# A change to a kernel

A Trainium2 kernel in Tile. Each change is traced through the code before it is run; then its result is given, and at the end why.

## The inputs

From the reference program:

~~~python
D_MODEL = 1024
BATCH = 1
SEQ = 128
DEPTH = 2
DEC_BATCH = 1
DEC_SEQ = 512
PAST_LEN = 128
GRID_W = 64
CHUNK = 64
H_A = 4
DK_A = 128
DV_A = 128
D_A = H_A * DV_A
H_B = 4
DK_B = 128
DV_B = 128
D_B = H_B * DV_B
D_MIX = D_A + D_B
D_FF = 2816
ROPE_BASE = 10000.0
EPS = 1e-6
GATE_FLOOR = 1e-12
IN_SIZES = [H_A * DK_A, H_A * DK_A, H_A * DK_A, D_A, D_A, H_B * DK_B, H_B * DK_B, D_B, D_B]
IN_OFFSETS = [int(v) for v in np.cumsum(IN_SIZES)[:-1]]
D_IN = int(sum(IN_SIZES))
kernel_name = "hybrid_hgrn2_retention_diffusion_step"
_drawn_inputs = setup_inputs
def setup_inputs(seed: int = 0) -> dict:
    key = jax.random.key(seed)
    ks = jax.random.split(key, 20)
    nrm = lambda k, shape, s: jax.random.normal(k, shape, jnp.float32) * s
    base_logit = jnp.log(2.0 ** (5.0 + jnp.arange(H_B, dtype=jnp.float32)) - 1.0)
    return {
        "x_prompt": nrm(ks[0], (BATCH, SEQ, D_MODEL), 1.0),
        "x_sample": nrm(ks[1], (DEC_BATCH, DEC_SEQ, D_MODEL), 1.0),
        "state_hgrn": nrm(ks[2], (DEC_BATCH, DEPTH, 2, H_A, DK_A, DV_A), 0.5),
        "state_ret": nrm(ks[3], (DEC_BATCH, DEPTH, 2, H_B, DK_B, DV_B), 0.5),
        "c": nrm(ks[4], (DEC_BATCH, D_MODEL), 1.0),
        "c_ctx": nrm(ks[5], (D_MODEL,), 1.0),
        "ada_w": nrm(ks[6], (DEPTH, D_MODEL, 6 * D_MODEL), 0.5 * D_MODEL ** -0.5),
        "ada_b": nrm(ks[7], (DEPTH, 6 * D_MODEL), 0.02),
        "norm_mix": 1.0 + nrm(ks[8], (DEPTH, D_MODEL), 0.05),
        "norm_ffn": 1.0 + nrm(ks[9], (DEPTH, D_MODEL), 0.05),
        "w_in": nrm(ks[10], (DEPTH, D_MODEL, D_IN), D_MODEL ** -0.5),
        "hgrn_lb_logits": nrm(ks[11], (DEPTH, 2, H_A * DK_A), 1.0),
        "hgrn_norm": 1.0 + nrm(ks[12], (DEPTH, D_A), 0.05),
        "ret_decay_logit": base_logit[None, None, :] + nrm(ks[13], (DEPTH, 2, H_B), 0.1),
        "ret_norm": 1.0 + nrm(ks[14], (DEPTH, D_B), 0.05),
        "w_out": nrm(ks[15], (DEPTH, D_MIX, D_MODEL), D_MIX ** -0.5),
        "w_up": nrm(ks[16], (DEPTH, D_MODEL, 2 * D_FF), D_MODEL ** -0.5),
        "w_down": nrm(ks[17], (DEPTH, D_FF, D_MODEL), D_FF ** -0.5),
        "norm_final": 1.0 + nrm(ks[18], (D_MODEL,), 0.05),
    }
def setup_inputs(seed=0):
    import zlib
    import numpy as np
    out = dict(_drawn_inputs(seed))
    spreads = {}
    factors = {'state_hgrn': 8.0, 'hgrn_norm': 5.598, 'ret_norm': 5.716, 'norm_ffn': 3.683}
    for name, (base, spread) in spreads.items():
        noise = np.random.default_rng([zlib.crc32(name.encode()), seed]).standard_normal(out[name].shape)
        drawn = base * np.exp(spread * noise) if base else spread * noise
        out[name] = __import__('jax').numpy.asarray(drawn.astype(out[name].dtype))
    for name, factor in factors.items():
        out[name] = (out[name] * factor).astype(out[name].dtype)
    return out
~~~

## The kernel

This version passes the check below. Parts that the changes do not touch are left out, as marked.

~~~python
import math
from contextlib import ExitStack, contextmanager
import numpy as np
import concourse.bass as bass
import concourse.tile as tile
from concourse import mybir
from concourse._compat import with_exitstack
F32 = mybir.dt.float32
F32R = mybir.dt.float32r
I32 = mybir.dt.int32
AF = mybir.ActivationFunctionType
ALU = mybir.AluOpType
AX = mybir.AxisListType
P = 128
DM = 1024
KT = DM // P
NT = 5
TOK = NT * P
HALF = TOK // 2
# ... lines 20 to 26 left out
OFF = {n: i * 512 for i, n in enumerate(["qa", "zf", "zb", "ia", "ga", "qb", "kb", "vb", "gb"])}
RAW_BUFS = 3
W_BUFS = 4
B_BUFS = 13
CH = (11, 11)
LATE = "r2"
LIM = (1, 1)
ORDER = ["h0", "a0", "h1", "b0", "r0", "h2", "r1", "a1", "b1", "r2", "h3", "r3"]
# ... lines 35 to 40 stand in the diff
PR_SPLIT = 0
PR_ADA = 0
PR_SCAN = 0
PE_SCAN = 0
PE_ADA = 0
# ... lines 46 to 53 left out
ADP_BUFS = 2
def view(t, off, dims):
    return bass.AP(t.tensor, t.offset + off, [list(t.ap[0])] + [list(d) for d in dims])
class Stream:
    def __init__(self, net, slots):
# ... lines 59 to 93 stand in the diff
            self.pump()
class PE:
    def __init__(self, net):
        self.net, self.off = net, 0
    def matmul(self, *a, **k):
        with self.net.prio(self.off):
            self.net.nc.tensor.matmul(*a, **k)
    def transpose(self, *a, **k):
        with self.net.prio(self.off):
            self.net.nc.tensor.transpose(*a, **k)
class Net:
    def __init__(self, ctx, tc, a, o):
        self.tc, self.nc, self.a, self.o = tc, tc.nc, a, o
        pool = lambda n, b, **k: ctx.enter_context(tc.tile_pool(name=n, bufs=b, **k))
        self.const = pool("const", 1)
        self.hTp = pool("hTp", 1)
        self.Bp = pool("Bp", B_BUFS)
        self.onp = pool("onp", 4)
        self.rawp = pool("rawp", RAW_BUFS)
        self.whp = pool("whp", W_BUFS)
        self.wlp = pool("wlp", W_BUFS)
        self.adp = pool("adp", ADP_BUFS)
# ... lines 116 to 121 left out
        self.acc = {}
# ... lines 123 to 126 left out
    def prio(self, off):
        if off == 0:
            yield
        else:
            p = self.tc.cur_priority
            self.tc.cur_priority = p - off
            yield
            self.tc.cur_priority = p + (self.tc.cur_priority - (p - off))
    def B(self, name, dt=F32):
        return self.Bp.tile([P, 1280], dt, tag="B", name=name)
    def ON(self, name, dt=F32):
        return self.onp.tile([P, 1280], dt, tag="on", name=name)
    def ps(self, name):
        return self.psp.tile([P, 1024], F32, tag="ps", name=name)
    def sm(self, name, n):
        return self.smp.tile([P, n], F32, tag="sm%d" % n, name=name)
# ... lines 143 to 170 left out
    def setup(self):
        nc, a = self.nc, self.a
        C = self.const
        self.x = C.tile([P, NT, DM], F32, name="x")
        self.ident = C.tile([P, P], F32, name="ident")
        self.onesr = C.tile([P, P], F32R, name="onesr")
        self.mask = C.tile([P, 5, P], I32, name="mask")
        self.rope = C.tile([P, 2, 512], F32, name="rope")
        self.ncol = C.tile([P, 8], F32, name="ncol")
        self.Dm = C.tile([P, DEPTH, NH, P], F32, name="Dm")
        self.cols = C.tile([P, 64], F32, name="cols")
        self.adab = C.tile([P, 96], F32, name="adab")
        self.lbc = C.tile([P, 2, 8], F32, name="lbc")
        self.oml = C.tile([P, 2, 8], F32, name="oml")
        self.gt = C.tile([P, 5, 16], F32, name="gt")
        self.hp = C.tile([P, 16], F32, name="hp")
# ... lines 187 to 219 stand in the diff
        nc.tensor.transpose(pt[:, :64], R1[:64, :P], self.ident[:64, :64])
        nc.tensor.transpose(pt[:, 128:224], R1[:96, P:2 * P], self.ident[:96, :96])
        nc.vector.tensor_copy(self.cols, pt[:, :64])
        nc.vector.tensor_copy(self.adab, pt[:, 128:224])
    def setup_lb(self):
        nc = self.nc
        V = nc.vector
        L0, L1 = self.cols[:, 48:56], self.cols[:, 56:64]
        m = self.sm("m", 8)
        V.tensor_tensor(m, L0, L1, op=ALU.max)
        d = self.sm("d", 16)
        V.tensor_tensor(d[:, :8], L0, m, op=ALU.subtract)
# ... lines 232 to 237 stand in the diff
        p = self.sm("p", 16)
        V.tensor_tensor(p[:, :8], e[:, :8], s, op=ALU.mult)
        V.tensor_tensor(p[:, 8:], e[:, 8:], s, op=ALU.mult)
        V.tensor_tensor(p[:, 8:], p[:, 8:], p[:, :8], op=ALU.add)
        for l in range(2):
            V.tensor_tensor(self.lbc[:, l], p[:, 8 * l:8 * l + 8], p[:, :8], op=ALU.subtract)
            V.tensor_scalar(self.lbc[:, l], self.lbc[:, l], 0.0, 1.0, op0=ALU.max, op1=ALU.min)
            V.tensor_scalar(self.oml[:, l], self.lbc[:, l], -1.0, 1.0, op0=ALU.mult, op1=ALU.add)
# ... lines 246 to 263 stand in the diff
        nc.gpsimd.tensor_tensor(u, self.ep, na, op=ALU.pow)
        yield
        z = self.sm("z", 16)
        V.tensor_scalar(z, u, 2.0, None, op0=ALU.add)
        V.reciprocal(z, z)
        V.tensor_tensor(z, z, u, op=ALU.mult)
        lg = self.const.tile([P, 16], F32, name="lg")
        w = self.const.tile([P, 3, 16], F32, name="w")
        V.tensor_tensor(w[:, 0], z, z, op=ALU.mult)
        K = 9
        V.tensor_scalar(w[:, 1], w[:, 0], 1.0 / (2 * K + 1), 1.0 / (2 * K - 1), op0=ALU.mult, op1=ALU.add)
        for k in range(K - 1, 0, -1):
            V.tensor_tensor(w[:, 1], w[:, 1], w[:, 0], op=ALU.mult)
            V.tensor_scalar(w[:, 1], w[:, 1], 1.0 / (2 * k - 1), None, op0=ALU.add)
        V.tensor_tensor(w[:, 1], w[:, 1], z, op=ALU.mult)
        V.tensor_scalar(w[:, 2], nx, 0.0, None, op0=ALU.max)
        V.scalar_tensor_tensor(w[:, 1], w[:, 1], 2.0, w[:, 2], op0=ALU.mult, op1=ALU.add)
        V.tensor_scalar(lg, w[:, 1], -1.0, None, op0=ALU.mult)
        for n in range(5):
            V.tensor_scalar(self.gt[:, n], lg, self.ncol[:, n:n + 1], None, op0=ALU.mult)
        yield
        t = self.ON("dmt")
        nc.scalar.activation(self.gt, self.gt, AF.Exp)
        for l in range(DEPTH):
            for h in range(NH):
                cf, cb = l * 8 + h, l * 8 + 4 + h
                u = t[:, 512 * (h % 2):512 * (h % 2) + 512]
                nc.scalar.activation(u[:, 0:128], dtri[:, 0:128], AF.Exp, scale=lg[:, cf:cf + 1])
                nc.scalar.activation(u[:, 128:256], dtri[:, 128:256], AF.Exp, scale=lg[:, cb:cb + 1])
# ... lines 293 to 298 stand in the diff
            a["x_sample"].rearrange("b (n p) d -> (b n) p d", p=P)[t - 1]
        self.nc.sync.dma_start(out=self.x[:, t], in_=src)
    def mod_fin(self, l, m, kts):
        V = self.nc.vector
        base = 48 * l + 24 * m
        k0, k1 = kts
        for c in range(2):
            G, S = self.modc[:, l, m, 0, c, k0:k1], self.modc[:, l, m, 1, c, k0:k1]
            V.tensor_tensor(S, S, self.adab[:, base + k0:base + k1], op=ALU.add)
            V.tensor_tensor(G, G, self.adab[:, base + 8 + k0:base + 8 + k1], op=ALU.add)
            ng = self.cols[:, 16 * m + 8 * l + k0:16 * m + 8 * l + k1]
# ... lines 310 to 382 stand in the diff
        for k in range(KT):
            w = self.adp.tile([P, 512], F32, tag="ad", name="adw")
            nc.sync.dma_start(out=w, in_=a["ada_w"][l, k * P:(k + 1) * P, col:col + 512])
            for c in range(2):
# ... lines 387 to 393 stand in the diff
        yield from sink(acc)
    def ada_cols(self, l, m, alloc):
        nc = self.nc
        for which in (1, 0):
            for hf in range(2):
                def sink(acc):
                    yield
                    pc = self.ps("pc")
                    for j in range(8):
                        self.pe.transpose(pc[:, j * P:(j + 1) * P], acc[:, j * P:(j + 1) * P], self.ident)
                    nc.vector.tensor_reduce(self.modc[:, l, m, 1 - which, :, hf * 4:hf * 4 + 4],
                                            pc.rearrange("p (c k n) -> p c k n", c=2, k=4), axis=AX.X, op=ALU.add)
                    yield
                yield from self.ada_chunk(l, 3072 * m + which * 1024 + hf * 512, alloc, sink)
        self.mod_fin(l, m, (0, 8))
    def ada_gate(self, l, m, alloc, out):
        nc, a = self.nc, self.a
        col0 = 3072 * m + 2048
        for c in range(2):
            g = alloc("gate")
            src = a["ada_b"][l, col0:col0 + 1024]
            nc.sync.dma_start(out=g[:, :1024], in_=bass.AP(src.tensor, src.offset, [[0, P], [1, 1024]]))
            out.append(g)
        for hf in range(2):
# ... lines 418 to 431 left out
    def sq(self, t, c0, n, slot, junk):
        self.nc.scalar.activation(junk[:, :n], self.x[:, t, c0:c0 + n], AF.Square,
                                  accum_out=self.ssq[:, t, slot:slot + 1])
    def rstd(self, t, parts):
        nc = self.nc
        ss = self.ssq[:, t, 0:1]
        if parts > 1:
            tot = self.sm("tot", 1)
            nc.vector.tensor_reduce(tot, self.ssq[:, t, 0:parts], axis=AX.X, op=ALU.add)
            ss = tot
        ms = self.sm("ms", 1)
        nc.vector.tensor_scalar(ms, ss, 1.0 / DM, EPS, op0=ALU.mult, op1=ALU.add)
        rs = self.sm("rs", 1)
        nc.gpsimd.tensor_tensor(rs, ms, self.hp[:, :1], op=ALU.pow)
        return rs
    def norm_a(self, t, alloc, parts=1):
        nc = self.nc
        xn = alloc("xn")
        if parts == 1:
            self.sq(t, 0, DM, 0, xn)
        rs = self.rstd(t, parts)
        nc.vector.tensor_scalar(xn[:, :DM], self.x[:, t], rs, None, op0=ALU.mult)
        return xn
    def norm_b(self, t, xn):
        pt = self.ps("pt")
        for k in range(KT):
            self.nc.tensor.transpose(pt[:, k * P:(k + 1) * P], xn[:, k * P:(k + 1) * P], self.ident)
        return pt
    def norm_c(self, t, src, l, m, ks=(0, KT)):
        nc = self.nc
        k0, k1 = ks
        km = (k0 + k1) // 2 if k1 - k0 < 8 else KM[m]
        c = 0 if t == 0 else 1
        full = self.ON("full")
        fv = full[:, :DM].rearrange("p (k n) -> p k n", k=KT)
        sv = src[:, :DM].rearrange("p (k n) -> p k n", k=KT)
        G, S = self.modc[:, l, m, 0, c], self.modc[:, l, m, 1, c]
        hi, lo = self.hT[:, 0, :, t * P:(t + 1) * P], self.hT[:, 1, :, t * P:(t + 1) * P]
        for k in range(k0, km):
            nc.scalar.activation(fv[:, k], sv[:, k], AF.Identity, bias=S[:, k:k + 1], scale=G[:, k:k + 1])
        bc = lambda v: v[:, km:k1].unsqueeze(2).to_broadcast([P, k1 - km, P])
        nc.vector.tensor_tensor(fv[:, km:k1], sv[:, km:k1], bc(G), op=ALU.mult)
        nc.vector.tensor_tensor(fv[:, km:k1], fv[:, km:k1], bc(S), op=ALU.add)
        nc.scalar.copy(hi[:, k0:k1], fv[:, k0:k1])
# ... lines 476 to 487 stand in the diff
            o = pss[u][:, 512 - cut + sl.start:512 - cut + sl.stop]
            for k in range(k0, k1):
                h_hi, h_lo = self.hT[:, 0, k, sl], self.hT[:, 1, k, sl]
# ... lines 491 to 505 stand in the diff
            if mid is not None and i == PUMPI:
                self.W.pump()
            if hf == 1 and k1 == KT:
                self.W.done()
                evacs[u](pss[u][:, 512 - cut:512 - cut + TOK].rearrange("p (a b) -> p a b", a=2))
            yield 5.1e-3 * (TOK - cut if hf else cut)
    def as_(self, ksrc, nslots, groups, evac, pump=True):
        slots = self.W.take(nslots)
        ks = [(s, j) for s, (hi, lo) in enumerate(slots) for j in range(hi.shape[1])]
        mm = self.nc.tensor.matmul
        nk = len(ks)
        for g in groups:
            ps = self.ps("ga")
            for gi, t in enumerate(g):
                o = ps[:, 256 * gi:256 * gi + 256]
                for i, (s, j) in enumerate(ks):
                    hi, lo = slots[s]
                    a_hi, a_lo = ksrc(i, t)
                    mm(o, a_hi, hi[:, j], start=i == 0, stop=False)
                    mm(o, a_hi, lo[:, j], start=False, stop=False)
                    mm(o, a_lo, hi[:, j], start=False, stop=i == nk - 1)
# ... lines 527 to 544 left out
    def hgrn_gemm(self, l, h, first, mid, lim):
        nc = self.nc
        st = {}
        F = st["F"] = self.B("F").rearrange("p (d t) -> p d t", d=2)
        KK = st["KK"] = self.B("KK").rearrange("p (d t) -> p d t", d=2)
        def gate(di, fd, kd):
            lb = self.lbc[:, l, 4 * di + h:4 * di + h + 1]
            om = self.oml[:, l, 4 * di + h:4 * di + h + 1]
            def evac(ps):
                v3 = lambda x: x.rearrange("p (a b) -> p a b", a=2)
                nc.scalar.activation(v3(F[:, fd]), ps, AF.Sigmoid)
                nc.scalar.activation(v3(KK[:, kd]), ps, AF.Sigmoid, scale=-1.0)
                nc.scalar.activation(F[:, fd], F[:, fd], AF.Identity, bias=lb, scale=om)
                nc.scalar.mul(KK[:, kd], KK[:, kd], om)
            return evac
        if not first:
            yield from self.ws(gate(0, 1, 0))
            yield from self.ws(gate(1, 0, 1))
            while len(self.chains) > lim:
                self.step("scan")
        QS = st["QS"] = self.B("QS").rearrange("p (d t) -> p d t", d=2)
        def evq(ps):
            q = QS[:, 0].rearrange("p (a b) -> p a b", a=2)
# ... lines 568 to 574 stand in the diff
    def hgrn_chain(self, l, h, st, vref, on):
        nc = self.nc
        V = nc.vector
        F, KK, QS = st["F"], st["KK"], st["QS"]
        V.tensor_scalar(F, F, FLOOR, None, op0=ALU.max)
        V.tensor_tensor(QS[:, 1], KK[:, 0], KK[:, 1], op=ALU.add)
        QQ = self.B("QQ").rearrange("p (d t) -> p d t", d=2)
        V.tensor_tensor(QQ, F, QS[:, 0:1].to_broadcast([P, 2, TOK]), op=ALU.mult)
        yield
        A = self.B("A")
        A5 = A[:, :TOK].rearrange("p (i t) -> p i t", i=NT)
        def lview(b):
            return [[2 * b, TOK // (2 * b)], [TOK + b, 2], [1, b]]
        def xcopy(b):
            X = self.B("X")
            xd = [[2 * b, TOK // (2 * b)], [b, 2], [1, b]]
            nc.scalar.copy(view(X, 0, xd), view(QQ, 0, lview(b)))
            nc.scalar.copy(view(X, TOK, xd), view(KK, 0, lview(b)))
            return X
        pd = self.ps("pd")
        for i in range(NT):
# ... lines 596 to 600 left out
        for lev in range(7):
# ... lines 602 to 613 left out
            V.tensor_tensor(fa, fa, view(F, b, [[TOK, 2], [2 * b, tb]]), op=ALU.mult)
            p5 = pl[:, :TOK].rearrange("p (i t) -> p i t", i=NT)
            if b < 32:
                V.copy_predicated(A5, self.mask[:, lev:lev + 1].to_broadcast([P, NT, P]), p5)
            else:
                for s0 in range(0, P, b):
                    t0 = s0 ^ b
                    nc.scalar.copy(A5[s0:s0 + b, :, t0:t0 + b], p5[s0:s0 + b, :, t0:t0 + b])
            yield
        T128 = self.smp.tile([P, 2, NT], F32, tag="t128", name="T128")
        V.tensor_copy(T128, view(F, 0, [[TOK, 2], [P, NT]]))
        S = self.B("S")
        S8 = S[:, :1024].rearrange("p (d j n) -> p d j n", d=2, j=4)
        nc.sync.dma_start(out=S8[:, :, 0], in_=self.a["state_hgrn"][0, l, :, h].rearrange("d k v -> k d v"))
        pk = self.ps("pk")
        order = [(0, 0), (0, 1), (0, 2), (0, 3), (1, 0), (1, 4), (1, 3), (1, 2)]
        for j, (d, i) in enumerate(order):
            self.pe.transpose(pk[:, j * P:(j + 1) * P], KK[:, d, i * P:(i + 1) * P], self.ident)
# ... lines 632 to 637 stand in the diff
            self.pe.matmul(pu[:, j * P:(j + 1) * P], kT[:, j * P:(j + 1) * P], v5[:, i, hc:hc + P],
                             start=True, stop=True)
# ... lines 640 to 645 stand in the diff
            self.pe.matmul(o, A5[:, i], v5[:, i, hc:hc + P], start=True, stop=i == 0)
            if i:
                self.pe.matmul(o, QQ[:, 1, i * P:(i + 1) * P], S8[:, 0, i - 1], start=False, stop=False)
                self.pe.matmul(o, QQ[:, 0, i * P:(i + 1) * P], S8[:, 1, 4 - i], start=False, stop=True)
        yield
        self.head_out(po[:, :TOK], A[:, TOK:], on, hc)
    def states(self, S, S8, pu, oname, l, h, dec):
        nc = self.nc
        for j in range(3):
            for d in range(2):
                i = (j + 1) if d == 0 else (4 - j)
                nc.vector.scalar_tensor_tensor(S8[:, d, j + 1], S8[:, d, j], dec(d, i),
                                               pu[:, (4 * d + j + 1) * P:(4 * d + j + 2) * P],
                                               op0=ALU.mult, op1=ALU.add)
        so = S[:, 1024:1280].rearrange("p (d n) -> p d n", d=2)
        nc.scalar.copy(so, pu.rearrange("p (d j n) -> p d j n", d=2, j=4)[:, :, 0])
        nc.scalar.dma_start(out=self.o[oname][0, l, :, h].rearrange("d k v -> k d v"), in_=so)
    def head_out(self, src, junk, on, hc):
        nc = self.nc
        ss = self.sm("hs", 16)
        for i in range(NT):
# ... lines 667 to 672 left out
    def ret_gemm(self, l, h):
        nc = self.nc
        QR = self.B("QR").rearrange("p (d t) -> p d t", d=2)
        for d in range(2):
            def evac(ps, d=d):
                o = QR[:, d].rearrange("p (a b) -> p a b", a=2)
                if d == 0:
                    nc.scalar.copy(o, ps)
                else:
                    nc.scalar.mul(o, ps, float(np.float32(P ** -0.5)))
            yield from self.ws(evac)
        return QR
    def ret_chain(self, l, h, QR, vref, on):
        nc = self.nc
        V = nc.vector
        SW = self.B("SW")
        sw = SW[:, :1024].rearrange("p (d t) -> p d t", d=2)
        for q in range(4):
            s = q ^ 1
            nc.scalar.copy(sw[32 * q:32 * q + 32], QR[32 * s:32 * s + 32, :, P:])
        Cb = self.rope[:, 0:1].to_broadcast([P, 2, 512])
        Sb = self.rope[:, 1:2].to_broadcast([P, 2, 512])
        qs = QR[:, :, P:]
        V.tensor_tensor(qs, qs, Cb, op=ALU.mult)
# ... lines 697 to 702 stand in the diff
        for i in range(NT):
            self.pe.matmul(pa[:, i * P:(i + 1) * P], QR[:, 1, i * P:(i + 1) * P], QR[:, 0, i * P:(i + 1) * P],
                             start=True, stop=True)
        V.tensor_tensor(A5, pa[:, :TOK].rearrange("p (i t) -> p i t", i=NT),
                        self.Dm[:, l, h:h + 1].to_broadcast([P, NT, P]), op=ALU.mult)
        S = self.B("Sr")
        S8 = S[:, :1024].rearrange("p (d j n) -> p d j n", d=2, j=4)
        nc.sync.dma_start(out=S8[:, :, 0], in_=self.a["state_ret"][0, l, :, h].rearrange("d k v -> k d v"))
        pk = self.ps("pkr")
        for i in range(NT):
            self.pe.transpose(pk[:, i * P:(i + 1) * P], QR[:, 1, i * P:(i + 1) * P], self.ident)
        kT = self.B("kTr")
# ... lines 715 to 721 left out
        for j, (o, i) in enumerate([(0, 0), (0, 1), (0, 2), (0, 3), (4, 0), (4, 4), (4, 3), (4, 2)]):
# ... lines 723 to 746 left out
    def mixer(self, l, mid):
        self.on = []
        self.g_m = []
        vr, on = {}, {}
        for i, op in enumerate(ORDER):
# ... lines 752 to 756 left out
            nm = "ab"[k == "r"] + str(j // 2)
# ... lines 758 to 773 left out
        self.on = [on[n] for n in ("a0", "a1", "b0", "b1")]
# ... lines 775 to 778 left out
    def g_unit(self, l, u):
        nc = self.nc
        on = self.on[u]
        ot = []
        def tpose(ts):
# ... lines 784 to 786 left out
            pt = self.ps("pto")
# ... lines 788 to 792 left out
            for c in range(2):
# ... lines 794 to 797 left out
                src = pt[:, c * n * P:(c + 1) * n * P]
# ... lines 799 to 803 left out
            sg = self.adp.tile([P, 512], F32, tag="ad", name="sg")
# ... lines 805 to 813 left out
    def x_add(self, gates, n0, t, ps, slot):
        nc = self.nc
        g = gates[0 if t == 0 else 1][:, n0:n0 + 256]
        tmp = self.adp.tile([P, 512], F32, tag="ad", name="xa")
        nc.vector.tensor_tensor(tmp[:, :256], ps, g, op=ALU.mult)
        xs = self.x[:, t, n0:n0 + 256]
        nc.vector.tensor_tensor(xs, xs, tmp[:, :256], op=ALU.add)
        if slot is not None:
            self.sq(t, n0, 256, slot, tmp[:, 256:])
    def w_out(self, l):
        self.finish("ada", (l, "gm"))
        def src(i, t):
            return self.oT[i][:, 0, t * P:(t + 1) * P], self.oT[i][:, 1, t * P:(t + 1) * P]
        for n in range(2):
# ... lines 828 to 830 left out
                self.x_add(self.g_m, 256 * n, t, ps[:, :256], n)
            yield from self.as_(src, 2, [[t] for t in range(NT)], evac)
        if l == 0:
            self.finish("ada", (0, "cf"))
# ... lines 835 to 843 stand in the diff
        mm = self.nc.tensor.matmul
        for n, t in order:
            ps = self.ps("ga")
            o = ps[:, :256]
            for i in range(KT):
                hi, lo = slots[2 * (n - 2) + i // 4]
                j = i % 4
                a_hi, a_lo = ksrc(i, t)
                mm(o, a_hi, hi[:, j], start=i == 0, stop=False)
                mm(o, a_hi, lo[:, j], start=False, stop=False)
                mm(o, a_lo, hi[:, j], start=False, stop=i == KT - 1)
                if i == 3:
                    yield 1.31
            if t == NT - 1:
                self.W.done(2, n == 2 or not HOLD)
            evac(n, t, ps)
            yield 1.31
    def flush_norm(self, l, m):
        while self.pend:
            t, xn = self.pend.pop(0)
            self.norm_c(t, self.norm_b(t, xn), l, m)
    def ffn(self, l, mid):
# ... lines 866 to 871 left out
        for ci, nch in enumerate(CH):
# ... lines 873 to 895 left out
            def src(i, t):
# ... lines 897 to 899 left out
            for n in range(4):
                fin = last and n == 3
                if fin and l + 1 < DEPTH:
                    self.drain("ada")
# ... lines 904 to 915 left out
    def final(self, t):
        nc = self.nc
        if t == 0:
            self.nf = self.ON("nf")
            src = self.a["norm_final"]
            nc.sync.dma_start(out=self.nf[:, :DM], in_=bass.AP(src.tensor, 0, [[0, P], [1, DM]]))
        y = self.B("y")
        rs = self.rstd(t, 4)
        nc.vector.scalar_tensor_tensor(y[:, :DM], self.x[:, t], rs, self.nf[:, :DM], op0=ALU.mult, op1=ALU.mult)
        if t == 0:
            dst = self.o["o_prompt"].rearrange("b t d -> (b t) d")
        else:
            dst = self.o["o_sample"].rearrange("b (n p) d -> (b n) p d", p=P)[t - 1]
        nc.sync.dma_start(out=dst, in_=y[:, :DM])
    def slots(self):
        a = self.a
        out = []
        def ws(w, c):
            out.append((w[:, c:c + P].rearrange("(k p) n -> p k n", p=P), KT, P))
        def as_(w, r0, nk, c):
            for k in range(0, nk, 4):
                kk = min(4, nk - k)
                r = r0 + k * P
                out.append((w[r:r + kk * P, c:c + 256].rearrange("(k p) n -> p k n", p=P), kk, 256))
        for l in range(DEPTH):
            wi, wo, wu, wd = a["w_in"][l], a["w_out"][l], a["w_up"][l], a["w_down"][l]
            for op in ORDER:
                k, j = op[0], int(op[1])
                if k in "ab":
                    as_(wi, 0, KT, OFF["ia" if k == "a" else "vb"] + 256 * j)
                for nm in {"h": ("zf", "zb", "qa"), "r": ("qb", "kb")}.get(k, ()):
                    ws(wi, OFF[nm] + P * j)
            for u in GO:
                as_(wi, 0, KT, OFF["gb" if u // 2 else "ga"] + 256 * (u % 2))
            for n in range(4):
                as_(wo, 0, KT, 256 * n)
            f0 = 0
            for nch in CH:
                for f in range(f0, f0 + nch):
                    ws(wu, f * P)
                    ws(wu, DFF + f * P)
                for n in range(4):
                    as_(wd, f0 * P, nch, 256 * n)
                f0 += nch
        return out
# ... lines 961 to 970 stand in the diff
            self.run(self.w_out(l), {"ada": Q_ADA[1]})
            self.run(self.ffn(l, lambda n=l: self.flush_norm(n, 1)), {"ada": Q_ADA[2]})
            mid = lambda n=l + 1: self.flush_norm(n, 0)
@with_exitstack
def tile_backbone(ctx: ExitStack, tc: tile.TileContext, a, o):
    Net(ctx, tc, a, o).build()
_INS = ["x_prompt", "x_sample", "state_hgrn", "state_ret", "c", "c_ctx", "ada_w", "ada_b", "norm_mix", "norm_ffn",
        "w_in", "hgrn_lb_logits", "hgrn_norm", "ret_decay_logit", "ret_norm", "w_out", "w_up", "w_down", "norm_final"]
_OUTS = [("o_prompt", (1, 128, 1024)), ("o_sample", (1, 512, 1024)),
         ("o_hgrn", (1, 2, 2, 4, 128, 128)), ("o_ret", (1, 2, 2, 4, 128, 128))]
def _consts():
    f = np.float32
    i = np.arange(P)
    mask = np.zeros((P, 5, P), np.int32)
    for lev in range(5):
        b = 1 << lev
        same = (i[:, None] // (2 * b)) == (i[None, :] // (2 * b))
        opp = ((i[:, None] // b) % 2) != ((i[None, :] // b) % 2)
        mask[:, lev] = same & opp
# ... lines 990 to 992 left out
    rope = np.zeros((P, 2, 512), f)
# ... lines 994 to 999 left out
    dtri = np.stack([np.maximum(d, 0), np.maximum(-d, 0), (d >= 0).astype(f), (d <= 0).astype(f)], 1)
    ncol = np.zeros((P, 8), f)
# ... lines 1002 to 1018 left out
~~~

## The check

Each version is built for the chip and then run in the instruction-level simulator with its race detector on. The run must end, and the outputs must be finite and agree with the reference within bounds. A version can fail by a data race, a semaphore race, a deadlock, NaN or inf, wrong values, a read of memory that it has not written, or a refusal by the build. The simulator fills memory that was never written with NaN and refuses most reads of bytes that still belong to an earlier tile. Tile gives a tile its slot at its first write; tiles of one tag take their slots in the order in which the code first writes them, while other ready work may be reordered; a deadlock over slots is found when the kernel is built. The race detector takes semaphore waits and drains, with what follows from them, as order. Queue order serves between TensorE's matmuls and transposes, except in the row-tile case below; on another engine it does not order a compute instruction's write after an earlier compute instruction's read, whatever the distance. It also counts as data races, when nothing orders them, two engines on one PSUM bank and 32-partition quadrant, reads included; two matmuls from different row tiles of one tiling mode into one bank and quadrant; and two Pool instructions in which different Q7 cores both read or both write the same 16 partitions, the cores being counted from each operand's start partition. A wait on an engine's compute instruction covers its earlier compute instructions. Most reads of SBUF or PSUM bytes last written under another tensor's name are refused, padding included.

## Change 1, to the kernel above

~~~diff
--- before.py
+++ after.py
@@ -35,6 +35,14 @@
 RR = 0
 GO = (0, 1, 2, 3)
 MIDI = 2
+ACC0 = -25.0
+XTV = (0, 2, 4)
+KD = 3
+AGE = 1
+YA = 0
+YB = 0
+YC = 0
+YD = 0
 PUMPI = 1
 CUT = 256
 LOP = 0
@@ -59,35 +67,36 @@
         self.net, self.slots = net, slots
         self.loaded = self.split = self.used = 0
         self.raw, self.ready = {}, {}
-    def pump(self, limit=W_BUFS):
+    def load(self):
+        src, kk, nn = self.slots[self.loaded]
+        raw = self.net.rawp.tile([P, 1024], F32, tag="raw", name="raw")
+        self.net.nc.sync.dma_start(out=raw[:, :kk * nn].rearrange("p (k n) -> p k n", k=kk), in_=src)
+        self.raw[self.loaded] = (raw, kk, nn)
+        self.loaded += 1
+    def cut(self):
         net, nc = self.net, self.net.nc
+        raw, kk, nn = self.raw.pop(self.split)
+        n = kk * nn
+        hi = net.whp.tile([P, 1024], F32R, tag="wh", name="wh")
+        lo = net.wlp.tile([P, 1024], F32R, tag="wl", name="wl")
+        nc.scalar.copy(hi[:, :n], raw[:, :n])
+        nc.vector.tensor_tensor(lo[:, :n], raw[:, :n], hi[:, :n].bitcast(F32), op=ALU.subtract)
+        self.ready[self.split] = (hi[:, :n].rearrange("p (k n) -> p k n", k=kk),
+                                  lo[:, :n].rearrange("p (k n) -> p k n", k=kk))
+        self.split += 1
+    def pump(self):
         while True:
-            moved = False
-            if self.split < self.loaded and self.split < self.used + min(limit, W_BUFS):
-                i = self.split
-                raw, kk, nn = self.raw.pop(i)
-                n = kk * nn
-                hi = net.whp.tile([P, 1024], F32R, tag="wh", name="wh")
-                lo = net.wlp.tile([P, 1024], F32R, tag="wl", name="wl")
-                with net.prio(PR_SPLIT):
-                    nc.scalar.copy(hi[:, :n], raw[:, :n])
-                    nc.vector.tensor_tensor(lo[:, :n], raw[:, :n], hi[:, :n].bitcast(F32), op=ALU.subtract)
-                self.ready[i] = (hi[:, :n].rearrange("p (k n) -> p k n", k=kk),
-                                 lo[:, :n].rearrange("p (k n) -> p k n", k=kk))
-                self.split += 1
-                moved = True
-            if self.loaded < len(self.slots) and self.loaded < self.split + min(limit, RAW_BUFS):
-                src, kk, nn = self.slots[self.loaded]
-                raw = net.rawp.tile([P, 1024], F32, tag="raw", name="raw")
-                nc.sync.dma_start(out=raw[:, :kk * nn].rearrange("p (k n) -> p k n", k=kk), in_=src)
-                self.raw[self.loaded] = (raw, kk, nn)
-                self.loaded += 1
-                moved = True
-            if not moved:
+            if self.split < self.loaded and self.split < self.used + W_BUFS:
+                self.cut()
+            elif self.loaded < len(self.slots) and self.loaded < self.split + RAW_BUFS:
+                self.load()
+            else:
                 return
-    def take(self, n=1, off=0):
-        assert self.split >= self.used + off + n, (self.split, self.used, off, n)
-        return [self.ready.pop(self.used + off + j) for j in range(n)]
+    def get(self, i):
+        assert i < self.split, (i, self.split)
+        return self.ready.pop(i)
+    def take(self, n):
+        return [self.get(self.used + j) for j in range(n)]
     def done(self, n=1, pump=True):
         self.used += n
         if pump:
@@ -187,33 +196,29 @@
         self.ep = C.tile([P, 16], F32, name="ep")
         self.ssq = C.tile([P, NT, 4], F32, name="ssq")
         self.modc = C.tile([P, DEPTH, 2, 2, 2, 8], F32, name="modc")
-        nc.sync.dma_start(out=self.ident, in_=a["ident"])
         R0 = self.ON("R0")
         nc.sync.dma_start(out=R0[0:8, :P], in_=a["c_ctx"].rearrange("(k p) -> k p", p=P))
         nc.sync.dma_start(out=R0[8:16, :P], in_=a["c"].rearrange("b (k p) -> (b k) p", p=P))
+        nc.scalar.dma_start(out=self.ident, in_=a["ident"])
+        R1 = self.R1 = self.ON("R1")
+        for r, nm, n, e in ((0, "norm_mix", 16, "l (k p) -> (l k) p"), (16, "norm_ffn", 16, "l (k p) -> (l k) p"),
+                            (32, "hgrn_norm", 8, "l (k p) -> (l k) p"), (40, "ret_norm", 8, "l (k p) -> (l k) p"),
+                            (48, "hgrn_lb_logits", 16, "l d (k p) -> (l d k) p")):
+            nc.scalar.dma_start(out=R1[r:r + n, :P], in_=a[nm].rearrange(e, p=P))
+        nc.scalar.dma_start(out=R1[:96, P:2 * P], in_=a["ada_b"].rearrange("l (k p) -> (l k) p", p=P))
+        self.lgx = C.tile([P, 16], F32, name="lgx")
+        nc.scalar.dma_start(out=self.lgx, in_=bass.AP(a["ret_decay_logit"].tensor, 0, [[0, P], [1, 16]]))
+        nc.scalar.dma_start(out=self.ncol, in_=a["ncol"])
         nc.gpsimd.memset(self.hp, -0.5)
         nc.gpsimd.memset(self.ep, float(np.float32(math.e)))
-        sr = self.B("sr", F32R)
-        srv = sr[:, :1024].rearrange("p (k n) -> p k n", k=KT)
-        nc.gpsimd.memset(sr[:, :1024].bitcast(F32), 0.0)
+        warm = self.sm("warm", 1)
+        nc.scalar.activation(warm, self.hp[:, :1], AF.Silu)
         nc.scalar.activation(R0[0:16, :P], R0[0:16, :P], AF.Silu)
         pt = self.ps("pt")
         nc.tensor.transpose(pt[:, :16], R0[:16, :P], self.ident[:16, :16])
         self.sTt = C.tile([P, 16], F32, name="sTt")
         nc.vector.tensor_copy(self.sTt, pt[:, :16])
         self.sT = self.sTt.rearrange("p (c k) -> p c k", c=2)
-        skc = self.sTt.rearrange("p (c k) -> p k c", c=2)
-        nc.vector.tensor_copy(srv[:, :, 0:2], skc)
-        nc.vector.tensor_tensor(srv[:, :, 2:4], skc, srv[:, :, 0:2].bitcast(F32), op=ALU.subtract)
-        self.srv = srv
-        R1 = self.ON("R1")
-        for r, nm, n, e in ((0, "norm_mix", 16, "l (k p) -> (l k) p"), (16, "norm_ffn", 16, "l (k p) -> (l k) p"),
-                            (32, "hgrn_norm", 8, "l (k p) -> (l k) p"), (40, "ret_norm", 8, "l (k p) -> (l k) p"),
-                            (48, "hgrn_lb_logits", 16, "l d (k p) -> (l d k) p")):
-            nc.scalar.dma_start(out=R1[r:r + n, :P], in_=a[nm].rearrange(e, p=P))
-        nc.scalar.dma_start(out=R1[:96, P:2 * P], in_=a["ada_b"].rearrange("l (k p) -> (l k) p", p=P))
-        nc.scalar.dma_start(out=self.mask, in_=a["mask"].rearrange("p (b s) -> p b s", b=5))
-        self.R1 = R1
     def setup_cols(self):
         nc, R1 = self.nc, self.R1
         pt = self.ps("pt")
@@ -232,6 +237,9 @@
         V.tensor_tensor(d[:, 8:], L1, m, op=ALU.subtract)
         e = self.sm("e", 16)
         nc.gpsimd.tensor_tensor(e, self.ep, d, op=ALU.pow)
+        return lambda: self.setup_lb2(e)
+    def setup_lb2(self, e):
+        V = self.nc.vector
         s = self.sm("s", 8)
         V.tensor_tensor(s, e[:, :8], e[:, 8:], op=ALU.add)
         V.reciprocal(s, s)
@@ -246,18 +254,16 @@
     def ret_tables(self):
         nc, a = self.nc, self.a
         V = nc.vector
-        lgx = self.sm("lgx", 16)
-        nc.sync.dma_start(out=lgx, in_=bass.AP(a["ret_decay_logit"].tensor, 0, [[0, P], [1, 16]]))
-        nc.sync.dma_start(out=self.ncol, in_=a["ncol"])
-        nc.sync.dma_start(out=self.rope, in_=a["rope"].rearrange("p (b s) -> p b s", b=2))
-        dtri = self.ON("dtri")
-        nc.sync.dma_start(out=dtri[:, :512], in_=a["dtri"])
+        lgx, dtri = self.lgx, self.ON("dtri")
+        nc.scalar.dma_start(out=dtri[:, :512], in_=a["dtri"])
+        nc.scalar.dma_start(out=self.mask, in_=a["mask"].rearrange("p (b s) -> p b s", b=5))
+        nc.scalar.dma_start(out=self.rope, in_=a["rope"].rearrange("p (b s) -> p b s", b=2))
         onef = self.adp.tile([P, 512], F32, tag="ad", name="onef")
         nc.gpsimd.memset(onef[:, :P], 1.0)
-        nc.vector.tensor_copy(self.onesr, onef[:, :P])
+        self.pin(nc.vector.tensor_copy(self.onesr, onef[:, :P]))
         yield
         nx = self.sm("nx", 16)
-        V.tensor_scalar(nx, lgx, -1.0, None, op0=ALU.mult)
+        self.pin(V.tensor_scalar(nx, lgx, -1.0, None, op0=ALU.mult))
         na = self.sm("na", 16)
         V.tensor_tensor(na, lgx, nx, op=ALU.min)
         u = self.sm("u", 16)
@@ -293,6 +299,8 @@
                 V.tensor_tensor(u[:, 256:512], u[:, 0:256], dtri[:, 256:512], op=ALU.mult)
                 V.tensor_tensor(self.Dm[:, l, h], u[:, 256:384], u[:, 384:512], op=ALU.add)
         yield
+    def pin(self, ins):
+        return self.tc.keep_in_program_order(ins)
     def load_x(self, t):
         a = self.a
         src = a["x_prompt"].rearrange("b t d -> (b t) d") if t == 0 else \
@@ -310,73 +318,103 @@
             V.scalar_tensor_tensor(G, G, 1.0, ng, op0=ALU.add, op1=ALU.mult)
     def ada_first(self):
         nc, a = self.nc, self.a
-        raws = []
-        xT = {}
+        V = nc.vector
+        raws, xn, rs, xt = [], {}, {}, {}
         def load(i):
-            hf, which, j = i // 8, 1 - (i // 4) % 2, i % 4
-            col = which * 1024 + hf * 512
-            w = self.B("adw")
-            nc.sync.dma_start(out=w[:, :1024].rearrange("p (k n) -> p k n", k=2),
-                              in_=a["ada_w"][0, 2 * j * P:(2 * j + 2) * P, col:col + 512].rearrange(
-                                  "(k p) n -> p k n", p=P))
-            raws.append(w)
-        for i in range(3):
-            load(i)
-        nxt = 3
-        for i in range(16):
-            hf, which, j = i // 8, 1 - (i // 4) % 2, i % 4
-            if nxt < 16:
-                load(nxt)
-                nxt += 1
-            if i in (1, 3, 5, 7, 9):
-                self.load_x(i // 2)
-            if j == 0:
-                pr = self.ps("pr")
-            w = raws.pop(0)
-            hi, lo = self.B("ahi", F32R), self.B("alo", F32R)
-            nc.scalar.copy(hi[:, :1024], w[:, :1024])
-            nc.vector.tensor_tensor(lo[:, :1024], w[:, :1024], hi[:, :1024].bitcast(F32), op=ALU.subtract)
-            for kk in range(2):
-                k = 2 * j + kk
-                for n, wv in enumerate((hi, lo)):
-                    nc.tensor.matmul(pr[:, :512], self.srv[:, k], wv[:, kk * 512:kk * 512 + 512],
-                                     start=k == 0 and n == 0, stop=k == KT - 1 and n == 1)
-            if j == 3:
-                row = self.B("row")
-                nc.scalar.copy(row[:4, :512], pr[:4, :512])
-                if i == 3:
-                    self.setup_cols()
-                pc = self.ps("pc")
-                for q in range(4):
-                    nc.tensor.transpose(pc[:, 4 * q:4 * q + 4], row[:4, q * P:(q + 1) * P], self.ident[:4, :4])
-                cc = self.sm("cc", 16)
-                nc.vector.tensor_copy(cc, pc[:, :16])
-                c3 = cc.rearrange("p (k c) -> p k c", c=4)
-                nc.vector.tensor_tensor(
-                    self.modc[:, 0, 0, 1 - which, :, hf * 4:hf * 4 + 4].rearrange("p c k -> p k c"),
-                    c3[:, :, 0:2], c3[:, :, 2:4], op=ALU.add)
-                if which == 0:
-                    self.mod_fin(0, 0, (hf * 4, hf * 4 + 4))
-            if i in (5, 7, 9, 11, 13):
-                t = (i - 5) // 2
-                xT[t] = self.norm_a(t, self.ON)
-            if i in (6, 8, 10, 12, 14):
-                t = (i - 6) // 2
-                pt = self.norm_b(t, xT[t])
-                xt = self.B("xt")
-                nc.scalar.copy(xt[:, :DM], pt)
-                xT[t] = xt
-            if i == 8:
-                self.setup_lb()
-            if i == 9:
-                self.new_hT()
-            if i >= 11:
-                self.norm_c(i - 11, xT[i - 11], 0, 0, (0, 4))
-            if i >= 14:
-                self.W.pump(i - 13)
+            col = (1 - i % 2) * 1024 + (i // 2) * 512
+            for j in range(4):
+                w = self.B("adw")
+                nc.sync.dma_start(out=w[:, :1024].rearrange("p (k n) -> p k n", k=2),
+                                  in_=a["ada_w"][0, 2 * j * P:(2 * j + 2) * P, col:col + 512].rearrange(
+                                      "(k p) n -> p k n", p=P))
+                raws.append(w)
+        pr, row = {}, {}
+        def mm(i, j0, j1):
+            if j0 == 0:
+                pr[i] = self.ps("pr")
+            for k in range(2 * j0, 2 * j1):
+                nc.tensor.matmul(pr[i][:2, :512], self.sT[:, :, k], raws[4 * i + k // 2][:, k % 2 * 512:k % 2 * 512 + 512],
+                                 start=k == 0, stop=k == KT - 1)
+            if j1 == 4:
+                row[i] = self.adp.tile([P, 512], F32, tag="ad", name="row")
+                nc.scalar.copy(row[i][:2, :512], pr[i][:2, :512])
+        def fin(i):
+            k0 = i // 2 * 4
+            pc = self.ps("pc")
+            for q in range(4):
+                nc.tensor.transpose(pc[:, 2 * q:2 * q + 2], row[i][:2, q * P:(q + 1) * P], self.ident[:2, :2])
+            dst = self.modc[:, 0, 0, i % 2, :, k0:k0 + 4]
+            bias = self.adab[:, 8 * (1 - i % 2) + k0:8 * (1 - i % 2) + k0 + 4]
+            V.tensor_tensor(dst, pc[:, :8].rearrange("p (k c) -> p c k", c=2),
+                            bias.unsqueeze(1).to_broadcast([P, 2, 4]), op=ALU.add)
+            if i % 2 == 0:
+                V.scalar_tensor_tensor(dst, dst, 1.0, self.cols[:, k0:k0 + 4].unsqueeze(1).to_broadcast([P, 2, 4]),
+                                       op0=ALU.add, op1=ALU.mult)
+        def sq(t):
+            xn[t] = self.ON("xn")
+            self.sq(t, 0, DM, 0, xn[t])
+            rs[t] = self.rstd(t, 1)
+        def tp(t):
+            V.tensor_scalar(xn[t][:, :DM], self.x[:, t], rs[t], None, op0=ALU.mult)
+            pt = self.norm_b(t, xn[t])
+            xt[t] = self.B("xt")
+            (V.tensor_copy if t in XTV else nc.scalar.copy)(xt[t][:, :DM], pt)
+        def ncc(t, hf, kd=KD):
+            k0, c = 4 * hf, 0 if t == 0 else 1
+            f = xt[t][:, :DM].rearrange("p (k n) -> p k n", k=KT)[:, k0:k0 + 4]
+            G, S = (self.modc[:, 0, 0, w, c, k0:k0 + 4] for w in range(2))
+            hi, lo = (self.hT[:, d, k0:k0 + 4, t * P:(t + 1) * P] for d in range(2))
+            for k in range(4):
+                if k >= kd:
+                    nc.scalar.activation(f[:, k], f[:, k], AF.Identity, bias=S[:, k:k + 1], scale=G[:, k:k + 1])
+                else:
+                    V.tensor_scalar(f[:, k], f[:, k], G[:, k:k + 1], S[:, k:k + 1], op0=ALU.mult, op1=ALU.add)
+            nc.scalar.copy(hi, f)
+            V.tensor_tensor(lo, f, hi.bitcast(F32), op=ALU.subtract)
+        load(0)
         for t in range(NT):
-            self.norm_c(t, xT[t], 0, 0, (4, 8))
-        self.W.pump()
+            self.load_x(t)
+        load(1)
+        for _ in range(3):
+            self.W.load()
+        load(2)
+        load(3)
+        self.new_hT()
+        mm(0, 0, 2)
+        self.setup_cols()
+        mm(0, 2, 4)
+        lb = self.setup_lb()
+        sq(0)
+        fin(0)
+        sq(1)
+        tp(0)
+        sq(2)
+        tp(1)
+        sq(3)
+        tp(2)
+        lb()
+        mm(1, 0, 1)
+        sq(4)
+        tp(3)
+        mm(1, 1, 3)
+        tp(4)
+        mm(1, 3, 4)
+        self.W.cut()
+        fin(1)
+        ncc(0, 0)
+        ncc(1, 0)
+        self.W.cut()
+        ncc(2, 0)
+        ncc(3, 0)
+        ncc(4, 0)
+        self.W.cut()
+        out = [(0, 0, 0, 4), lambda: mm(2, 0, 2), (1, 0, 0, 4), lambda: mm(2, 2, 4),
+               (0, 1, 0, 4), lambda: fin(2), (2, 0, 0, 4), lambda: mm(3, 0, 2), (1, 1, 0, 4),
+               lambda: mm(3, 2, 4), (2, 1, 0, 4), lambda: fin(3)]
+        out += [lambda t=t: ncc(t, 1) for t in range(NT)]
+        out += [(u, hf, 4, 8) for hf in range(2) for u in range(3)]
+        out.append(self.W.pump)
+        return out
     def ada_chunk(self, l, col, alloc, sink):
         nc, a = self.nc, self.a
         acc = alloc("acc")
@@ -387,7 +425,7 @@
                 d = acc[:, 512 * c:512 * c + 512]
                 s = self.sT[:, c, k:k + 1]
                 if k == 0:
-                    nc.vector.tensor_scalar(d, w, s, None, op0=ALU.mult)
+                    self.pin(nc.vector.tensor_scalar(d, w, s, None, op0=ALU.mult))
                 else:
                     nc.vector.scalar_tensor_tensor(d, w, s, d, op0=ALU.mult, op1=ALU.add)
             yield
@@ -476,12 +514,13 @@
         (nc.gpsimd if LOP else nc.vector).tensor_tensor(lo[:, k0:k1], fv[:, k0:k1], hi[:, k0:k1].bitcast(F32), op=ALU.subtract)
     def new_hT(self):
         self.hT = self.hTp.tile([P, 2, KT, TOK], F32R, tag="hT", name="hT")
-    def ws(self, *evacs, mid=None, ksplit=False):
+    def ws(self, *evacs, mid=None, order=None):
         n = len(evacs)
         slots = [None] * n
         pss = [None] * n
-        cut = HALF if mid is None else CUT
+        cut = HALF if mid is None and order is None else CUT
         mm = self.nc.tensor.matmul
+        base = self.W.used
         def part(u, hf, k0, k1):
             hi, lo = slots[u]
             sl = slice(cut, TOK) if hf else slice(0, cut)
@@ -491,15 +530,16 @@
                 mm(o, hi[:, k], h_hi, start=k == 0, stop=False)
                 mm(o, hi[:, k], h_lo, start=False, stop=False)
                 mm(o, lo[:, k], h_hi, start=False, stop=k == KT - 1)
-        if ksplit:
-            order = [(u, hf, 0, 4) for u in range(n) for hf in range(2)] + \
-                [(u, hf, 4, 8) for u in range(n) for hf in range(2)]
-        else:
+        if order is None:
             order = [(u, hf, 4 * q, 4 * q + 4) for hf in range(2) for u in range(n) for q in range(2)]
-        for i, (u, hf, k0, k1) in enumerate(order):
+        for i, op in enumerate(order):
+            if callable(op):
+                op()
+                continue
+            u, hf, k0, k1 = op
             if pss[u] is None:
                 pss[u] = self.ps("gw")
-                slots[u], = self.W.take(off=u)
+                slots[u] = self.W.get(base + u)
             part(u, hf, k0, k1)
             if mid is not None and i == MIDI:
                 mid()
@@ -568,7 +608,9 @@
             nc.scalar.activation(q, ps, AF.Sigmoid)
             nc.vector.tensor_tensor(q, q, ps, op=ALU.mult)
         if first:
-            yield from self.ws(gate(0, 1, 0), gate(1, 0, 1), evq, mid=mid, ksplit=mid is None)
+            yield from self.ws(gate(0, 1, 0), gate(1, 0, 1), evq, mid=mid, order=self.boot_order)
+            self.boot_order = None
+            self.boot.close()
         else:
             yield from self.ws(evq)
         return st
@@ -632,6 +674,8 @@
         kT = self.B("kT")
         nc.scalar.copy(kT[:, :1024], pk)
         yield
+        if YB:
+            yield
         v5, hc = vref[0], (h % 2) * P
         pu = self.ps("pu")
         for j, (d, i) in enumerate(order):
@@ -640,6 +684,8 @@
         self.states(S, S8, pu, "o_hgrn", l, h,
                     lambda d, i: T128[:, 1 - d, i:i + 1])
         yield
+        if YC:
+            yield
         po = self.ps("po")
         for i in range(NT):
             o = po[:, i * P:(i + 1) * P]
@@ -697,6 +743,8 @@
         V.tensor_tensor(sw, sw, Sb, op=ALU.mult)
         V.tensor_tensor(qs, qs, sw, op=ALU.add)
         yield
+        if YA:
+            yield
         A = self.B("Ar")
         A5 = A[:, :TOK].rearrange("p (i t) -> p i t", i=NT)
         pa = self.ps("pa")
@@ -835,9 +883,13 @@
         self.new_hT()
         def evac2(n, t, ps):
             self.x_add(self.g_m, 256 * n, t, ps[:, :256], n)
-            self.flush_norm(l, 1)
+            age[0] += 1
+            if age[0] >= AGE or n == 3 and t > 2:
+                self.flush_norm(l, 1)
             if n == 3:
                 self.pend.append((t, self.norm_a(t, self.ON, 4)))
+                age[0] = 0
+        age = [0]
         yield from self.as2(src, OUT_ORDER, evac2)
     def as2(self, ksrc, order, evac):
         slots = self.W.take(4)
@@ -961,10 +1013,13 @@
     def build(self):
         nc = self.nc
         self.W = Stream(self, self.slots())
+        self.boot = ExitStack()
+        self.boot.enter_context(self.tc.manual_schedule())
         self.setup()
-        self.ada_first()
+        self.boot_order = self.ada_first()
         self.lanes.append(("tables", self.ret_tables()))
         self.lanes.append(((0, "cf"), self.ada_cols(0, 1, self.ON)))
+        self.acc["ada"] = ACC0
         mid = None
         for l in range(DEPTH):
             self.run(self.mixer(l, mid), {"scan": Q_SCAN, "ada": Q_ADA[0]})
~~~

### Trace

1. The hunks, in order.
- Constants: `ACC0`, `XTV=(0,2,4)`, `KD=3`, `AGE=1`, `YA..YD=0`.
- `Stream`: `pump` is split into `load` (tag `raw`, 3 slots) and `cut` (tags `wh`, `wl`, 4 each); `get(i)` is new.
- `setup`: `sr` (tag `B`) goes; `R1`, `lgx`, `ncol`, `ident` load on the scalar queue; a `warm` Silu is added; the `mask` load leaves.
- `setup_lb`: second half deferred as `setup_lb2`.
- `ret_tables`: loads `dtri`, `mask`, `rope`; two `pin` calls.
- `pin`: calls `keep_in_program_order`.
- `ada_first`: rewritten; 16 `adw` and 5 `xt` tiles of tag `B` (13 slots), `xn` of tag `on` (4), `row` of tag `ad` (2), `pr`, `pc`, `pt` of tag `ps`.
- `ada_chunk`: one `pin`.
- `ws`: takes `order` with callables; `cut` becomes 256.
- `hgrn_gemm`: passes `boot_order`, then closes `boot`.
- `YB`, `YC`, `YA`: optional yields.
- `evac2`: `age` counter.
- `build`: enters `tc.manual_schedule()` before `setup`; sets `acc["ada"]`.

2. Inert hunks. The `Y*` flags are 0. In `evac2`, `age[0] += 1` gives at least 1, so `age[0] >= AGE` always flushes as before.

3. Values of the new modulation. For i=0, `col = 1024`, `dst` index `i % 2 = 0` (G), bias `adab[:, 8:12]`, factor `cols[:, 0:4]`; this equals `mod_fin` with l=m=0. For i=1, `col = 0`, S, bias `adab[:, 0:4]`. For i=3, `col = 512`, `k0 = 4`, bias `adab[:, 4:8]`. `mm` contracts `sT[:, :, k]` (128×2, fp32) with `raws[4i + k//2]`, half `k % 2`, which holds rows `(2j+kk)*P`. The output `[:2, :512]` fills one bank, with `start` at k=0 only. The transposes give columns `2q + c`, read as `(k c)`. `fin` has one PSUM input. `setup_cols()` precedes `fin(0)`, so `adab` and `cols` are written. The arithmetic agrees.

4. `ws` with `order`. With cut 256, hf=0 writes columns 256..512 (first bank) and hf=1 writes 512..896 (second bank), so each open group owns its bank. `(u, hf, 0, 4)` reads `hT` k 0..3, written by `ncc(t, 0)` for all five t; `(u, hf, 4, 8)` follows `ncc(t, 1)`. Three `load` and three `cut` calls give `split = 3`, so `get(0..2)` meets its assert. A `ps` tile is 4 KiB a partition, so four at most exist. The peak is three `gw` plus `pr[3]`; `pc` of `fin(3)` takes the slot of `pr[3]` after the `row` copy. The pool size is left out.

5. Tag `on`, 4 slots: `R0`, `R1`, `xn0`, `xn1`. `xn2` needs `R0` (freed by the setup transpose), `xn3` needs `R1` (freed by `setup_cols`), `xn4` needs `xn0` (freed by `tp(0)`). Every release comes earlier in the code. Tag `ad`: `row[0]` is freed by `fin(0)` before `row[2]` is written.

6. Tag `B`, 13 slots. Can every first write get a slot? First writes in code order: `load(0)` to `load(3)` write raws 0..15 before any `mm`, then `xt0..xt4`.
- Raws 0..12 fill all 13 slots.
- Raws 13, 14, 15 need raws 0, 1, 2, read by `mm(0,0,2)` and `mm(0,2,4)`. Those matmuls need nothing that the sync queue issues later, so this resolves.
- `xt0` takes the slot of raw 3, freed by `mm(0,2,4)`.
- Now live: raws 4..15 (12) and `xt0`, which lasts until `ncc(0, 1)`. That is 13.
- `xt1` needs raw 4, read only by `mm(1,0,1)` (k=0,1). Raws 8..15 are read only in `mm(2,…)` and `mm(3,…)`, inside `ws`.
- `xt2` needs raw 5, read by `mm(1,1,3)`; `xt3` needs raw 6; `xt4` needs raw 7, read by `mm(1,3,4)`.
So `xt1` to `xt4` each depend on a release that the code writes later than their own first write.

7. Follow `xt1` with each engine in the written order. The call sequence is `tp(1)`, `sq(3)`, `tp(2)`, `lb()`, `mm(1, 0, 1)`.
- ScalarE: `nc.scalar.copy(xt[1][:, :DM], pt)` (1 is not in `XTV`) waits for raw 4's slot. The Square of `sq(3)` stands behind it.
- VectorE: `tensor_scalar(ms, ss, …)` of `rstd(3)` reads `ssq[:, 3, 0:1]` from that Square. The scaling `V.tensor_scalar(xn[2]…)` of `tp(2)` stands behind it.
- TensorE: the transposes of `norm_b(2, xn[2])` read the scaled `xn[2]`. `mm(1,0,1)` stands behind them.
The Trainium skill, "PSUM — Partial Sum Buffer", states that the ScalarE and VectorE queues are strict FIFO and that matmuls start and complete in program order. The chain then closes: copy of `xt1` → `mm(1,0,1)` → transposes of tile 2 → scaling of `xn2` → `ms` of tile 3 → Square of tile 3 → copy of `xt1`.

8. Is there a second cycle? `V.tensor_copy(xt[2]…)` (2 is in `XTV`) needs raw 5, freed by `mm(1,1,3)`. On TensorE that follows the transposes of `tp(3)`, which read `xn[3]` scaled by a VectorE instruction written after the copy of `xt2`. This cycle uses two engines and stands even if step 7's were broken. For `xt3` and `xt4` the freeing matmuls follow only their own transposes, so these two resolve.

9. Can reordering break the cycles? A scheduler free to move ready work could lift `mm(1,…)` and the scaling of `xn2` ahead; `pt1`, `pt2`, `pr[1]` would hold three `ps` slots, and the chain would open. The printed code removes that freedom by name: `self.boot.enter_context(self.tc.manual_schedule())` runs before `setup()`, and `self.boot.close()` runs only after the first `ws`. All of `ada_first` lies inside. The hand-interleaved call list, and `pin` used only for work outside that region, are written for an order kept as traced. In that order steps 7 and 8 hold regardless of timing.

10. Moved writes. `ident` is loaded before its first transpose in code, and `lgx` and `ncol` in `setup`, before `ret_tables`. `mask` is now written in the first step of the `tables` lane and read by `V.copy_predicated(A5, self.mask…)` in `hgrn_chain`, while `acc["ada"]` starts at -25. The lines that step the lanes are left out, so this order is not decided here. It would matter only in a kernel that builds.

11. Neighbours of added instructions. `warm` reads `hp[:, :1]` after its memset. `ncc` updates `f` in place, k 0..2 on VectorE and k 3 on ScalarE, in SBUF, and the `hi` copy reads all four through tracked dependencies on the `xt` tile. `e` stays live until `lb()` while `na` and `u` of tag `sm16` come later. Nothing here adds a fault.

12. Weighing. Values, banks and tags `on`, `ad`, `raw` close on printed lines. Tag `B` does not: sixteen `adw` loads ahead of five `xt` tiles on 13 slots force `xt1` and `xt2` to wait for matmuls queued behind work that depends on them. Such a slot deadlock is found at build, ahead of the merely possible early read of `mask`. The forecast is a deadlock; a pass needs the boot region still to be reordered.

Verdict before the run: it deadlocks (chance of passing: 27 in 100).

### Result

The version deadlocked.

~~~text
DeadlockException: Deadlock detected!
Tile raw_554 (needed by I-555, InstDMACopy from kernel.py::73) is waiting for a slot of tag 'raw' (without tag= or offset=, a tile's tag is its name) of pool 'rawp' (bufs=3); all of that tag's slots are held by raw_147, raw_149, raw_151.
Tile xt_240 (needed by I-241, InstTensorCopy from kernel.py::361) is waiting for a slot of tag 'B' of pool 'Bp' (bufs=13); all of that tag's slots are held by adw_139, adw_141, adw_143, adw_145, adw_153, adw_155, adw_157, adw_159, adw_161, adw_163, adw_165, adw_167, xt_222.
If the tiles on a line above must be live at the same time, raise bufs= for their tag or give some of them another tag.
  line 1070, in kernel: with tile.TileContext(nc) as tc:
~~~

## Trying a fix

Steps 6 and 7 found it. `xt_240` is `xt1`: `xt_222` is `xt0`, and the twelve held `adw` tiles are raws 4 to 15. `raw_554` waits behind it, since the three cuts never run. Each freeing `mm(1, …)` must precede the copy that needs its slot.

~~~diff
--- before.py
+++ after.py
@@ -390,14 +390,14 @@
         tp(0)
         sq(2)
+        mm(1, 0, 1)
         tp(1)
         sq(3)
+        mm(1, 1, 3)
         tp(2)
         lb()
-        mm(1, 0, 1)
         sq(4)
         tp(3)
-        mm(1, 1, 3)
+        mm(1, 3, 4)
         tp(4)
-        mm(1, 3, 4)
         self.W.cut()
         fin(1)
~~~

Raw 4 is now freed before `xt1`, raws 5 and 6 before `xt2` and `xt3`, and raw 7 before `xt4`. Raws 4 to 7 load without waiting, so TensorE can reach those matmuls. `pr[1]` lives longer, beside the transposes' PSUM tiles; four slots suffice, but the pool size is not printed. The larger risk is the `mask` load in the delayed `tables` lane, which the deadlock could have hidden. Chance of passing: 72 in 100.

The patched version read memory that it had not written, or went out of bounds.

~~~text
RuntimeError: Attempt to read data for sbuf tensor mask_90 (id: 9) accessed memory that's uninitialized
~~~

### A second try, on top of the first

The deadlock is gone: the first patch held, and a fault that it had hidden now shows. The message names `mask_90`, the tile made by `self.mask = C.tile([P, 5, P], I32, name="mask")`. Its only write was moved by the change from `setup` into the first step of `ret_tables`, a lane. The same change sets `acc["ada"]` to `ACC0 = -25.0`, which likely holds that lane back past the first `hgrn_chain`, where `V.copy_predicated(A5, self.mask…)` reads the tile; step 10 left this open. A write later in the code cannot serve that read. The load has to precede every chain in the code whatever the lane's pace, so it returns to the end of `setup`. `rope` is read only in `ret_chain`, which also needs that lane's later `Dm`, and it was loaded there before, so it stays.

~~~diff
--- before.py
+++ after.py
@@ -220,4 +220,5 @@
         nc.vector.tensor_copy(self.sTt, pt[:, :16])
         self.sT = self.sTt.rearrange("p (c k) -> p c k", c=2)
+        nc.scalar.dma_start(out=self.mask, in_=a["mask"].rearrange("p (b s) -> p b s", b=5))
     def setup_cols(self):
         nc, R1 = self.nc, self.R1
@@ -257,5 +258,4 @@
         lgx, dtri = self.lgx, self.ON("dtri")
         nc.scalar.dma_start(out=dtri[:, :512], in_=a["dtri"])
-        nc.scalar.dma_start(out=self.mask, in_=a["mask"].rearrange("p (b s) -> p b s", b=5))
         nc.scalar.dma_start(out=self.rope, in_=a["rope"].rearrange("p (b s) -> p b s", b=2))
         onef = self.adp.tile([P, 512], F32, tag="ad", name="onef")
~~~

`setup` runs before any lane or chain, so the mask write now comes first in the code and Tile orders the read after it. The tile is a constant with its own space, so no slot count changes. What remains is the delayed lane: `onesr`, `rope`, `Dm` and `gt` are still written there, and the lines that finish it before `ret_chain` are not printed. The version before relied on the same lane for them, which weighs towards a pass. Chance of passing: 80 in 100.

The patched version passed the check.

The run confirms both patches: the slots resolve, and `mask` is written before its first read (not run on a chip). It cures both faults. The first cause's "must precede" is too strong: step 8 shows that `xt3` and `xt4` resolve anyway, so moving `mm(1, 3, 4)` may be unneeded. That `ACC0` holds the lane back rests on left-out lines. The `mask` load loses its later place; one `next` on `ret_tables` before the mixer might also serve, untested.

## Why change 1 failed

Two rules of Tile decide the case. A tile takes its slot at its first write, in code order per tag; before the change `ada_first` loaded only three `adw` ahead and ran without `manual_schedule()`. A read is ordered only behind writes that stand earlier in the code; before the change `setup` itself wrote `mask`, so the pace of the lanes could not matter.

On a chip. The build stops while the instructions are being ordered, so no program exists and nothing reaches a chip.

The trace in hindsight. Step 6 decided the first fault with its count of live tiles, and step 7 closed the cycle at `xt1`. Step 9 inferred that the written order is kept under `manual_schedule()`; the deadlock fits that, since no matmul of `mm(1, …)` had freed a slot. The second cycle of step 8, at `xt2`, was not reached; the patched version has `mm(1, 1, 3)` ahead of `tp(2)`, which removes it. Step 10 left the order of `mask` open, and the second run settled it: the early read was real, hidden behind the deadlock as step 12 had ranked them. Step 4 left the size of the `ps` pool open; the patched version passes with `pr[1]` written earlier, so the pool serves that order.

To carry over. When a change hoists loads ahead of their consumers in a region whose order is fixed by hand, count the live tiles of the shared tag at each first write against `bufs`. Check that each slot needed is freed by an instruction that does not queue behind work depending on that write. When a change moves a constant's load into a lane that is stepped later, check that the write still comes before its first read in the code.
